# A change to a kernel

A Trainium2 kernel in Tile. Each change is traced through the code before it is run; then its result is given, and at the end why.

## The inputs

From the reference program:

~~~python
D_MODEL = 1024
BATCH = 1
SEQ = 512
DEPTH = 2
HEAD_DIM = 64
N_HEADS_A = D_MODEL // (2 * HEAD_DIM)
N_HEADS_B = D_MODEL // (2 * HEAD_DIM)
N_HEADS_DIFF = D_MODEL // (2 * HEAD_DIM)
DILATED_CONFIGS = ((128, 1), (512, 4), (2048, 16))
WINDOW_Q_BLOCK = 128
MOBA_BLOCK = 256
MOBA_TOPK = 3
MOBA_Q_CHUNK = 32
DIFF_Q_BLOCK = 128
ROPE_THETA = 500000.0
ROPE_DIM = HEAD_DIM // 4
D_FF = -(-(8 * D_MODEL) // (3 * 256)) * 256
NORM_EPS = 1e-5
ATTN_SCALE = HEAD_DIM ** -0.5
NEG_INF = -1e30
kernel_name = 'hybrid_dilated_moba_diffattn_block'
_drawn_inputs = setup_inputs
def setup_inputs(seed: int = 0) -> dict:
    key = jax.random.key(seed)
    ks = jax.random.split(key, 20)
    n_even = (DEPTH + 1) // 2
    n_odd = DEPTH // 2
    w_ab_in = 3 * (N_HEADS_A + N_HEADS_B) * HEAD_DIM
    w_ab_out = (N_HEADS_A + N_HEADS_B) * HEAD_DIM
    w_diff_in = 3 * N_HEADS_DIFF * 2 * HEAD_DIM
    w_diff_out = N_HEADS_DIFF * 2 * HEAD_DIM
    nrm = lambda k, shape, scale: scale * jax.random.normal(k, shape, jnp.float32)
    gain = lambda k, shape: 1.0 + nrm(k, shape, 0.02)
    offset = jax.random.randint(ks[1], (BATCH, 1), 0, 4096, dtype=jnp.int32)
    positions = (offset + jnp.arange(SEQ, dtype=jnp.int32)[None, :]).astype(jnp.int32)
    return {
        'x': nrm(ks[0], (BATCH, SEQ, D_MODEL), 1.0),
        'positions': positions,
        'ab_norm_g': gain(ks[2], (n_even, D_MODEL)),
        'ab_w_in': nrm(ks[3], (n_even, D_MODEL, w_ab_in), D_MODEL ** -0.5),
        'ab_w_out': nrm(ks[4], (n_even, w_ab_out, D_MODEL), w_ab_out ** -0.5),
        'diff_norm_g': gain(ks[5], (n_odd, D_MODEL)),
        'diff_w_in': nrm(ks[6], (n_odd, D_MODEL, w_diff_in), D_MODEL ** -0.5),
        'diff_w_out': nrm(ks[7], (n_odd, w_diff_out, D_MODEL), w_diff_out ** -0.5),
        'diff_lambda_q1': nrm(ks[8], (n_odd, HEAD_DIM), 0.1),
        'diff_lambda_k1': nrm(ks[9], (n_odd, HEAD_DIM), 0.1),
        'diff_lambda_q2': nrm(ks[10], (n_odd, HEAD_DIM), 0.1),
        'diff_lambda_k2': nrm(ks[11], (n_odd, HEAD_DIM), 0.1),
        'diff_subln_g': gain(ks[12], (n_odd, 2 * HEAD_DIM)),
        'ffn_norm_g': gain(ks[13], (DEPTH, D_MODEL)),
        'ffn_w_gate': nrm(ks[14], (DEPTH, D_MODEL, D_FF), D_MODEL ** -0.5),
        'ffn_w_up': nrm(ks[15], (DEPTH, D_MODEL, D_FF), D_MODEL ** -0.5),
        'ffn_w_down': nrm(ks[16], (DEPTH, D_FF, D_MODEL), D_FF ** -0.5),
        'final_norm_g': gain(ks[17], (D_MODEL,)),
    }
def setup_inputs(seed=0):
    import zlib
    import numpy as np
    out = dict(_drawn_inputs(seed))
    spreads = {}
    factors = {'ab_norm_g': 5.784,
     'diff_norm_g': 3.022,
     'diff_lambda_k1': 8.0,
     'diff_lambda_q2': 8.0,
     'diff_subln_g': 31.992,
     'final_norm_g': 8.283,
     'ffn_norm_g': 6.635}
    for name, (base, spread) in spreads.items():
        noise = np.random.default_rng([zlib.crc32(name.encode()), seed]).standard_normal(out[name].shape)
        drawn = base * np.exp(spread * noise) if base else spread * noise
        out[name] = __import__('jax').numpy.asarray(drawn.astype(out[name].dtype))
    for name, factor in factors.items():
        out[name] = (out[name] * factor).astype(out[name].dtype)
    return out
~~~

## The kernel

This version passes the check below. Parts that the changes do not touch are left out, as marked.

~~~python
import math
from contextlib import ExitStack
import numpy as np
import concourse.bass as bass
import concourse.tile as tile
from concourse import mybir
from concourse._compat import with_exitstack
F32 = mybir.dt.float32
F32R = mybir.dt.float32r
BF = mybir.dt.bfloat16
I32 = mybir.dt.int32
AF = mybir.ActivationFunctionType
OP = mybir.AluOpType
PSUM = bass.MemoryType.PSUM
D = 1024
S = 512
DH = 64
DFF = 2816
NC = D // 128
NF = DFF // 128
EPS = 1e-5
LAM0 = 0.8 - 0.6 * math.exp(-0.3)
BIG = 1e30
MAGIC = 12582912.0
def _parts(x, bits):
    out = []
    for b in bits:
        e = math.floor(math.log2(abs(x)))
        q = 2.0 ** (e - b + 1)
        p = math.floor(x / q) * q
        out.append(p)
        x -= p
    out.append(x)
    return out
class Buf:
    __slots__ = ("tag", "seq", "t", "slot", "ops", "left", "end", "tok")
    def __init__(self, tag, seq):
        self.tag, self.seq, self.t, self.slot = tag, seq, None, None
        self.ops, self.left, self.end, self.tok = [], 0, 0.0, {}
class Op:
    __slots__ = ("i", "alts", "fn", "pred", "succ", "bufs", "dma", "rank", "boost", "wait", "ready", "done")
    def __init__(self, i, alts, fn, dma):
        self.i, self.alts, self.fn, self.dma = i, alts, fn, dma
        self.pred, self.succ, self.bufs = set(), [], []
        self.rank = self.wait = 0.0
        self.ready = {e: 0.0 for e, _ in alts}
        self.done = None
        self.boost = 0.0
class Sched:
    def __init__(self, tags, scopes):
        self.tags, self.scopes = tags, scopes
        self.ops, self.queue = [], {t: [] for t in tags}
        self.boost = 0.0
    def buf(self, tag):
        b = Buf(tag, len(self.queue[tag]))
        self.queue[tag].append(b)
        return b
    def op(self, alts, fn, r=(), w=(), dma=0):
        o = Op(len(self.ops), alts, fn, dma)
        o.boost = self.boost
        self.ops.append(o)
        for toks, wr in ((r, False), (w, True)):
            for b, k in toks:
                if not b.ops or b.ops[-1] is not o:
                    b.ops.append(o)
                    o.bufs.append(b)
                lw, rd = b.tok.get(k, (None, []))
                if lw is not None and lw is not o:
                    o.pred.add(lw)
                if wr:
                    o.pred.update(x for x in rd if x is not o)
                    b.tok[k] = (o, [])
                else:
                    rd.append(o)
                    b.tok[k] = (lw, rd)
        return o
    def run(self, opened, emit):
# ... lines 78 to 122 left out
        while n_done < len(ops):
# ... lines 124 to 164 left out
            cost = dict(o.alts)[e]
            if o.dma:
                eng[e] = st + cost
                dma_free = max(dma_free, st + cost + 600) + o.dma / 360.0
                end = dma_free + 900
            else:
# ... lines 171 to 176 left out
            for s_ in o.succ:
                for x, _ in s_.alts:
                    s_.ready[x] = max(s_.ready[x], end + (0.0 if o.dma else lat(e, x)))
                s_.wait -= 1
                if s_.wait == 0:
                    for x, _ in s_.alts:
                        av[x].append(s_)
            for b in o.bufs:
                b.left -= 1
                b.end = max(b.end, end)
                sc = self.tags[b.tag][0]
                scope_left[sc] -= 1
                scope_end[sc] = max(scope_end.get(sc, 0.0), end)
                if b.left == 0:
                    free[b.tag].append((b.end + LAT, b.slot))
        return max(eng.values())
ORDER = ("Q0 Q1 A0 V1 Q2 A1 Q3 A2 V2 Q4 A3 Q5 A4 Q6 A5 Q7 V3 A6 A7",
         "Q0 V1 Q1 A0 Q2 A1 Q3 A2 V2 Q4 A3 Q5 A4 Q6 A5 Q7 V3 A6 A7")
LAT = 150.0
XTRA = (3, 4)
CUTS = [(0, 256), (256, 256)]
BST = [0.0, 20000.0]
SQB = 5000.0
TB = 5000.0
PB = 20000.0
FE = "V"
WARM = 8
LATS = {"TT": 0.0, "TA": 197.0, "TV": 197.0, "AT": 240.0, "VT": 202.0, "GT": 202.0, "VV": 127.0, "AA": 143.0,
        "VA": 128.0, "AV": 142.0}
def lat(a, b):
    return LATS.get(a + b, 150.0)
SLACK = 20.0
def vtt(n, extra=0):
    return 66 + n / 0.96 + 64 * extra
def vts(n, extra=0):
    return 66 + n / 1.92 + 64 * extra
def gtt(n):
    return 150 + 2.1 * n
def act(n, extra=0, psum=False):
    return (51 if psum else 93) + n * 0.833 + 93 * extra
@with_exitstack
def trunk(ctx, tc, xT, pos, consts_in, gv, lamv, wv0, wqk0, wo0, wgu0, wd0, wv1, wqk1, wo1, wgu1, wd1, out):
    nc = tc.nc
    V, A, G, T = nc.vector, nc.scalar, nc.gpsimd, nc.tensor
    E = {"V": V, "A": A, "G": G, "T": T}
    AT, FF = (1, 3), (2, 4)
    tags = {}
    shapes = {}
    def tag(name, shape, dt, n, scope=0):
        tags[name] = (scope, n)
        shapes[name] = (shape, dt)
    R5 = [128, 512]
    tag("h", [128, NC, 512], F32, 1)
    tag("xo", [128, NC, 2, 512], F32R, 1)
    tag("ck", R5, F32, 1)
    tag("sk", R5, F32, 1)
    tag("acc", R5, F32, 1)
    tag("sq", R5, F32, 2)
    tag("wraw", [128, 1024], F32, 2)
    tag("whl", [128, 2, 1024], F32R, 4)
    tag("cc", [128, 640], F32, 1)
    tag("onesr", [128, 128], F32R, 1)
    tag("gvt", [128, 73], F32, 1)
    tag("ones", [128, 1], F32, 1)
    tag("small", [128, 48], F32, 1)
    tag("gap", [128, 48], F32, 1)
    tag("set", None, None, 1)
    for n, c in (("g", 3), ("s", 2), ("t", 2), ("o", 1)):
        tag("ps_" + n, R5, F32, c)
    for L in range(2):
        sc = AT[L]
        for n, shp, dt, c in (("v", [128, 4, 2, 256], F32R, 2), ("sh", R5, F32, 2), ("a", R5, F32, 2),
                              ("kk", [128, 2, 512], F32R, 4), ("qs", R5, F32R, 4), ("lg", R5, F32, 4),
                              ("pt", [128, 2, 1664], F32R, 2), ("of", R5, F32, 1),
                              ("ot", [128, 2, 512], F32R, 8), ("col", [128, 4], F32, 8)):
            tag(f"{n}{L}", shp, dt, c, sc)
        if L == 1:
            tag("ss1", [128, 2, 512], F32R, 1, sc)
        else:
            tag("ma0", R5, F32, 1, sc)
        sc = FF[L]
        for n, shp, dt, c in (("ht", [128, 2, 512], F32R, NF), ("rbc", R5, F32, 1), ("gs", R5, F32, 3),
                              ("us", R5, F32, 3)):
            tag(f"{n}{L}", shp, dt, c, sc)
    tag("fo", [128, 2, 256], F32, 4, 4)
    S_ = Sched(tags, None)
    op, buf = S_.op, S_.buf
    def dma(dst, src, r, w, nbytes):
        op([("S", 520)], lambda e: nc.sync.dma_start(dst(), src()), r, w, dma=nbytes)
    def copy(e_alts, out_, in_, n, r, w, scale=1.0, extra=0, psum=False):
        alts = []
        for e in e_alts:
            alts.append((e, act(n, extra, psum) if e == "A" else (vtt(n, extra) if psum else vts(n, extra))))
        def fn(e):
            sc = scale() if callable(scale) else scale
            if e == "A":
                A.activation(out_(), in_(), AF.Copy, scale=sc)
            elif isinstance(sc, float) and sc == 1.0:
                V.tensor_copy(out_(), in_())
            else:
                V.tensor_scalar(out_(), in_(), sc, None, OP.mult)
        op(alts, fn, r, w)
    def tt(e_alts, out_, a, b, o, n, r, w):
        op([(e, vtt(n) if e == "V" else gtt(n)) for e in e_alts],
           lambda e: E[e].tensor_tensor(out_(), a(), b(), o), r, w)
    def stt(out_, a, s, b, o0, o1, n, r, w):
        op([("V", vtt(n, 1))], lambda e: V.scalar_tensor_tensor(out_(), a(), s(), b(), o0, o1), r, w)
    def ts(out_, a, s1, s2, o0, o1, n, r, w):
        def fn(e):
            V.tensor_scalar(out_(), a(), s1() if callable(s1) else s1, s2, o0, *([o1] if o1 is not None else []))
        op([("V", vts(n))], fn, r, w)
    def func(out_, in_, f, n, r, w, scale=1.0, bias=None, accum=None, extra=0):
        def fn(e):
            kw = {}
            if bias is not None:
                kw["bias"] = bias()
            if accum is not None:
                kw["accum_out"] = accum()
            A.activation(out_(), in_(), f, scale=scale, **kw)
        op([("A", act(n, extra))], fn, r, w)
    def mm(out_, l, r_, n, start, stop, r, w, cost=None):
        op([("T", cost or max(256, n) / 2.4 + 3)],
           lambda e: T.matmul(out_(), l(), r_(), start=start, stop=stop), r, w)
    def tr(out_, in_, r, w):
        op([("T", 108)], lambda e: T.transpose(out_(), in_(), ident()), r + [(cc, None)], w)
    h, xo, cc, gvt = buf("h"), buf("xo"), buf("cc"), buf("gvt")
    ones, onesr, ck, sk = buf("ones"), buf("onesr"), buf("ck"), buf("sk")
    acc, sm, st_ = buf("acc"), buf("small"), buf("set")
    def ident():
        return cc.t[:, 0:128]
    SET = [(st_, None)]
    def table_set(name):
        op([("A", 1300)], lambda e: A.preload_act_table_set(name), (), SET)
    rcol = lambda i: sm.t[:, i:i + 1]
    RC = [(sm, ("rcol", 0))]
    def slab(src, n, pieces=1, alts="VG"):
        raw, w = buf("wraw"), buf("whl")
        m = n // pieces
        for k in range(pieces):
            cs_ = slice(k * m, k * m + m)
            dma(lambda cs_=cs_: raw.t[:, cs_], lambda cs_=cs_: src[:, cs_], (), [(raw, k)], m * 512)
            copy("A", lambda cs_=cs_: w.t[:, 0, cs_], lambda cs_=cs_: raw.t[:, cs_], m, [(raw, k)], [(w, (0, k))])
            tt(alts, lambda cs_=cs_: w.t[:, 1, cs_], lambda cs_=cs_: raw.t[:, cs_],
               lambda cs_=cs_: w.t[:, 0, cs_].bitcast(F32), OP.subtract, m, [(raw, k), (w, (0, k))], [(w, (1, k))])
        return w
    def slab_acc(src):
        raw, w = buf("wraw"), buf("whl")
        dma(lambda: raw.t, lambda: src, (), [(raw, 0)], 1024 * 512)
        copy("A", lambda: w.t[:, 0, :], lambda: raw.t, 1024, [(raw, 0)], [(w, (0, 0))])
        copy("A", lambda: w.t[:, 1, :], lambda: raw.t, 1024, [(raw, 0)], [(w, (1, 0))], scale=-1.0)
        op([("G", 1100)], lambda e: G.dma_start(w.t[:, 1, :], src, accum_op=OP.add), [(w, (1, 0))], [(w, (1, 0))],
           dma=2 * 1024 * 512)
        return w
    def slab_in(src, tag_):
        raw, w = buf("wraw"), [buf(tag_), buf(tag_)]
        dma(lambda: raw.t, lambda: src, (), [(raw, 0)], 1024 * 512)
        for k in range(2):
            cs_ = slice(k * 512, k * 512 + 512)
            split(lambda k=k: w[k].t[:, 0, :], lambda k=k: w[k].t[:, 1, :], lambda cs_=cs_: raw.t[:, cs_], 512,
                  [(raw, 0)], (w[k], (0, 0)), (w[k], (1, 0)))
        return w
    def split(hi, lo, src, n, r, thi, tlo, alts="VG"):
        copy("A", hi, src, n, r, [thi])
        tt(alts, lo, src, lambda: hi().bitcast(F32), OP.subtract, n, r + [thi], [tlo])
    def operand(c, gi):
        g = lambda: gvt.t[:, gi * 8 + c:gi * 8 + c + 1]
        copy("A", lambda: xo.t[:, c, 0, :], lambda: h.t[:, c, :], 512, [(h, c), (gvt, None)], [(xo, (c, 0))],
             scale=g, extra=1)
        stt(lambda: xo.t[:, c, 1, :], lambda: h.t[:, c, :], g, lambda: xo.t[:, c, 0, :].bitcast(F32),
            OP.mult, OP.subtract, 512, [(h, c), (xo, (c, 0)), (gvt, None)], [(xo, (c, 1))])
    def square(c, alts):
        if c == 0:
            func(lambda: acc.t, lambda: h.t[:, c, :], AF.Square, 512, [(h, c)], [(acc, None)])
        else:
            sq = buf("sq")
            func(lambda: sq.t, lambda: h.t[:, c, :], AF.Square, 512, [(h, c)], [(sq, None)])
            tt(alts, lambda: acc.t, lambda: acc.t, lambda: sq.t, OP.add, 512, [(sq, None)], [(acc, None)])
    def mm3(p, w, j, x, c, start, stop, t0=0, tn=512):
        if isinstance(w, list):
            w, j = w[j // 4], j % 4
        wh = lambda: w.t[:, 0, j * 128:(j + 1) * 128]
        wl = lambda: w.t[:, 1, j * 128:(j + 1) * 128]
        xh, th, xl, tl = x(c)
        P = [(p, None)]
        po, sl = (lambda: p.t[:, :tn]), slice(t0, t0 + tn)
        mm(po, wh, lambda: xh()[:, sl], tn, start, False, [(w, (0, 0)), th], P)
        mm(po, wh, lambda: xl()[:, sl], tn, False, False, [(w, (0, 0)), tl], P)
        mm(po, wl, lambda: xh()[:, sl], tn, False, stop, [(w, (1, 0)), th], P)
    def xop(c):
        return (lambda: xo.t[:, c, 0, :]), (xo, (c, 0)), (lambda: xo.t[:, c, 1, :]), (xo, (c, 1))
    def rstd_cols():
        p = buf("ps_s")
        for i in range(4):
            mm(lambda i=i: p.t[:, i:i + 1], lambda i=i: acc.t[:, i * 128:(i + 1) * 128], lambda: ones.t, 1, True, True,
               [(acc, None), (ones, None)], [(p, i)], cost=110)
        newton(lambda: p.t[:, 0:4], [(p, i) for i in range(4)], 0, 4)
    def newton(src, r, c0, n):
        col = lambda k: (lambda: sm.t[:, k + c0:k + c0 + n])
        key = lambda k: (sm, (k, c0))
        ms, y, t = col(4), col(8), col(12)
        if isinstance(src, list):
            for i, s_ in enumerate(src):
                ts(lambda i=i: ms()[:, i:i + 1], s_, 1.0 / D, EPS, OP.mult, OP.add, 1, [r[i]], [key("ms")])
        else:
            ts(ms, src, 1.0 / D, EPS, OP.mult, OP.add, n, r, [key("ms")])
        func(y, ms, AF.Ln, n, [key("ms")] + SET, [key("y")])
        func(y, y, AF.Exp, n, SET, [key("y")], scale=-0.5)
        stt(t, y, lambda: -0.5, y, OP.mult, OP.mult, n, [key("y")], [key("t")])
        tt("V", t, t, ms, OP.mult, n, [key("ms")], [key("t")])
        stt(col(0), t, lambda: 1.5, y, OP.add, OP.mult, n, [key("t"), key("y")], [(sm, ("rcol", c0))])
    def rstd_rows(L):
        rbc = buf(f"rbc{L}")
        p = buf("ps_s")
        for i in range(4):
            mm(lambda i=i: p.t[:, i * 128:(i + 1) * 128], lambda i=i: rcol(i).to_broadcast([128, 128]), ident, 1,
               True, True, RC + [(cc, None)], [(p, None)], cost=220)
        copy("A", lambda: rbc.t, lambda: p.t, 512, [(p, None)], [(rbc, None)], psum=True)
        return rbc
    def rope_angles():
        pool = [buf("a0"), buf("sh0")]
        n = [0]
        def t_():
            i = n[0] % 32
            n[0] += 1
            b, k = pool[i // 16], i % 16
            return (lambda: b.t[:, k * 32:(k + 1) * 32]), [(b, k)]
        def rnd(x, m):
            y, z = t_(), t_()
            ts(y[0], x[0], m, None, OP.add, None, 32, x[1], y[1])
            ts(z[0], y[0], m, None, OP.subtract, None, 32, y[1], z[1])
            return z
        def st3(a, s, b, op1=OP.add):
            y = t_()
            stt(y[0], a[0], lambda: s, b[0], OP.mult, op1, 32, a[1] + b[1], y[1])
            return y
        def scal(x, s):
            y = t_()
            ts(y[0], x[0], s, None, OP.mult, None, 32, x[1], y[1])
            return y
        f8 = lambda ap: ap.rearrange("p (a f) -> p a f", f=8)
        pi_ = buf("posi")
        S_.boost = PB
        dma(lambda: pi_.t, lambda: pos, (), [(pi_, None)], 2048)
        S_.boost = 1e6
        pf = (lambda: sm.t[:, 16:20]), [(sm, "pf")]
        op([("V", 70)], lambda e: V.tensor_copy(pf[0](), pi_.t), [(pi_, None)], pf[1])
        ang = t_()
        op([("V", 100)], lambda e: V.tensor_tensor(f8(ang[0]()), pf[0]().unsqueeze(2).to_broadcast([128, 4, 8]),
                                                   f8(gvt.t[:, 41:73]), OP.mult), pf[1] + [(gvt, None)], ang[1])
        turns = []
        r = ang
        for e in (24, 16):
            q = rnd(r, MAGIC * 2.0 ** e)
            r2 = t_()
            tt("V", r2[0], r[0], q[0], OP.subtract, 32, r[1] + q[1], r2[1])
            r = r2
            dgt = scal(q, 2.0 ** -e)
            f = (2.0 ** e / (2 * math.pi)) % 1.0
            fh = round(f * 65536) / 65536
            u = scal(dgt, fh)
            u = st3(rnd(u, MAGIC), -1.0, u)
            turns.append(st3(dgt, f - fh, u))
        w = t_()
        tt("V", w[0], turns[0][0], turns[1][0], OP.add, 32, turns[0][1] + turns[1][1], w[1])
        w = st3(rnd(w, MAGIC), -1.0, w)
        k = rnd(scal(r, 1.0 / (2 * math.pi)), MAGIC)
# ... lines 443 to 452 left out
        cosc, sinc = (lambda: cs.t[:, 0:32]), (lambda: cs.t[:, 32:64])
        func(sinc, rc[0], AF.Sin, 32, rc[1] + SET, [(cs, "s")])
        ab = st3(rc, -1.0, rc, OP.max)
        cr = t_()
        ts(cr[0], ab[0], -1.0, math.pi / 2, OP.mult, OP.add, 32, ab[1], cr[1])
        func(cosc, cr[0], AF.Sin, 32, cr[1] + SET, [(cs, "c")])
        op([("A", 1300)], lambda e: A.preload_act_table_set("natural_log_exp_and_others"),
           [(cs, "s"), (cs, "c")], SET)
    def rope_tables(L):
        for (dst, c0, key) in ((ck, 0, "c"), (sk, 32, "s")):
            e_ = buf(f"sh{L}")
            v4 = lambda e_=e_: e_.t.rearrange("p (a x) -> p a x", x=128)
            op([("G", 400)], lambda e, v4=v4, key=key: G.memset(v4(), 1.0 if key == "c" else 0.0), (), [(e_, None)])
            src = lambda c0=c0: cs.t[:, c0:c0 + 32].rearrange("p (a f) -> p a f", f=8)
            for b in (0, 64):
                for o_, sg in ((0, -1.0), (8, 1.0)):
                    sgn = sg if key == "s" else 1.0
                    ts(lambda b=b, o_=o_, v4=v4: v4()[:, :, b + o_:b + o_ + 8], src, sgn, None, OP.mult, None, 32,
                       [(cs, key)], [(e_, None)])
            for i in range(4):
                ts(lambda i=i, v4=v4: v4()[:, i, :], lambda i=i, v4=v4: v4()[:, i, :], lambda i=i: rcol(i), None,
                   OP.mult, None, 128, RC, [(e_, None)])
            p = buf("ps_t")
            for i in range(4):
                tr(lambda i=i, p=p: p.t[:, i * 128:(i + 1) * 128], lambda i=i, v4=v4: v4()[:, i, :], [(e_, None)],
                   [(p, None)])
            copy("A", lambda dst=dst: dst.t, lambda p=p: p.t, 512, [(p, None)], [(dst, None)], psum=True)
    swap = [(i + 8) % 16 if i < 16 else i for i in range(32)]
    def mixer(L, wv, wqk, wo, gi_next):
        vt = {}
        def vgroup(g, first=False, mid=None):
            pieces = 4 if first else 1
            ws = [slab(wv[g, s], 1024, pieces) if first else slab_acc(wv[g, s]) for s in range(2)]
            v = buf(f"v{L}")
            vt[2 * g], vt[2 * g + 1] = (v, 0), (v, 1)
            ps = {}
            def gemm(tb, c):
                if c == 0:
                    ps[tb] = buf("ps_o" if first and tb == 3 else "ps_g")
                p = ps[tb]
                P = [(p, None)]
                w, j = ws[c // 4], c % 4
                k = j * pieces // 4
                wh = lambda: w.t[:, 0, j * 256:(j + 1) * 256]
                wl = lambda: w.t[:, 1, j * 256:(j + 1) * 256]
                xh = lambda: xo.t[:, c, 0, tb * 128:(tb + 1) * 128]
                xl = lambda: xo.t[:, c, 1, tb * 128:(tb + 1) * 128]
                po = lambda: p.t[:, :256]
                mm(po, xh, wh, 256, c == 0, False, [(xo, (c, 0)), (w, (0, k))], P)
                mm(po, xl, wh, 256, False, False, [(xo, (c, 1)), (w, (0, k))], P)
                mm(po, xh, wl, 256, False, c == NC - 1, [(xo, (c, 0)), (w, (1, k))], P)
            def evac(tb):
                p = ps[tb]
                P = [(p, None)]
                dv = 64 if L == 0 else 128
                vz = lambda: v.t[:, tb].rearrange("p q (x z d) -> p (q x) z d", z=2, d=dv)
                hi = lambda: vz()[:, :, 0, :]
                lo = lambda: vz()[:, :, 1, :]
                src = lambda: p.t[:, :256].rearrange("p (q d) -> p q d", d=dv)
                sc = lambda: rcol(tb)
                copy("A", hi, src, 256, P + RC, [(v, (tb, 0))], scale=sc, extra=1, psum=True)
                stt(lo, src, sc, lambda: hi().bitcast(F32), OP.mult, OP.subtract, 256,
                    P + RC + [(v, (tb, 0))], [(v, (tb, 1))])
            if first:
                for c in range(NC):
                    for tb in range(4):
                        gemm(tb, c)
                mid()
            for tb in range(4):
                if not first:
                    for c in range(NC):
                        gemm(tb, c)
                if g == 0 and (tb == 0):
                    S_.boost = TB
                    rstd_cols()
                    S_.boost = 0.0
                evac(tb)
        def qk_gemm(i):
            w = slab(wqk[i], 1024) if L + i == 0 else slab_acc(wqk[i])
            p = buf("ps_s" if L + i == 0 else "ps_g")
            for c in range(NC):
                mm3(p, w, c, xop, c, c == 0, c == NC - 1)
            return p
        def qk_rope(p):
            P = [(p, None)]
            sh, a = buf(f"sh{L}"), buf(f"a{L}")
            op([("V", vtt(512))], lambda e: V.stream_shuffle(sh.t, p.t, swap), P, [(sh, None)])
            tt("V", lambda: a.t, lambda: p.t, lambda: ck.t, OP.mult, 512, P + [(ck, None)], [(a, None)])
            tt("GV", lambda: sh.t, lambda: sh.t, lambda: sk.t, OP.mult, 512, [(sk, None)], [(sh, None)])
            tt("GV", lambda: a.t, lambda: a.t, lambda: sh.t, OP.add, 512, [(sh, None)], [(a, None)])
            return a
        def stack(a, b, hi, lo, thi, tlo, alts="V"):
            own = lambda: a.t[b * 64:b * 64 + 64]
            split(hi, lo, own, 512, [(a, None)], thi, tlo, alts)
        def pair_qk(i):
            q, k = [], []
            half = [slice(0, 64), slice(64, 128)]
            a = qk_rope(early.pop() if early else qk_gemm(2 * i))
            for b in range(2):
                t = buf(f"qs{L}")
                stack(a, b, lambda t=t, b=b: t.t[half[b]], lambda t=t, b=b: t.t[half[1 - b]], (t, 0), (t, 1))
                q.append(t)
            a = qk_rope(qk_gemm(2 * i + 1))
            for b in range(2):
                t = buf(f"kk{L}")
                stack(a, b, lambda t=t, b=b: t.t[half[b], 0], lambda t=t, b=b: t.t[half[1 - b], 0], (t, 0), (t, 1))
                for z in range(2):
                    dma(lambda t=t, b=b, z=z: t.t[half[b ^ 1 ^ z], 1].bitcast(F32),
                        lambda t=t, b=b, z=z: t.t[half[b ^ z], 0].bitcast(F32), [(t, z)], [(t, 2 + z)], 2 ** 17)
                k.append(t)
            return q, k
        ot = {}
        mask_b = (lambda: cc.t[:, 128:640]), (cc, None)
        mask_a = (lambda: ma.t), (ma, None)
        def logits(q, k, i, mask):
            w = (i + 1) * 128
            p, lg, col = buf("ps_s"), buf(f"lg{L}"), buf(f"col{L}")
            P = [(p, None)]
            for z in range(2):
                mm(lambda: p.t[:, :w], lambda: q.t[:, i * 128:i * 128 + 128], lambda z=z: k.t[:, z, :w], w,
                   z == 0, z == 1, [(q, 0), (q, 1), (k, 2 * z), (k, 2 * z + 1)], P)
            op([("V", vtt(w) + 10)], lambda e: V.tensor_tensor_reduce(
                lg.t[:, :w], p.t[:, :w], mask[0]()[:, 512 - w:], -0.125, 3.0e38, OP.add, OP.min,
                col.t[:, 0:1]), P + [mask[1]], [(lg, None), (col, 0)])
            func(lambda: lg.t[:, :w], lambda: lg.t[:, :w], AF.Exp, w, SET + [(col, 0)], [(lg, None), (col, 1)],
                 scale=-1.0, bias=lambda: col.t[:, 0:1], accum=lambda: col.t[:, 1:2], extra=2)
            op([("V", 76)], lambda e: V.reciprocal(col.t[:, 2:3], col.t[:, 1:2]), [(col, 1)], [(col, 2)])
            return lg, col
        def transposes(lg, i, pt):
            p = buf("ps_t")
            P = [(p, None)]
            w = (i + 1) * 128
            for j in range(i + 1):
                tr(lambda j=j: p.t[:, j * 128:j * 128 + 128], lambda j=j: lg.t[:, j * 128:j * 128 + 128],
                   [(lg, None)], P)
            p3 = lambda: p.t[:, :w].rearrange("p (j c) -> p j c", c=128)
            def dst(z):
                t = pt.t[:, z, i * 128:i * 128 + 128]
                return bass.AP(tensor=t.tensor, offset=t.offset, ap=[list(t.ap[0]), [384, i + 1], [1, 128]])
# ... lines 592 to 618 left out
        def att_diff(hp, q2, k2):
            pt = buf(f"pt{L}")
            for i in range(4):
# ... lines 622 to 630 left out
                transposes(l0, i, pt)
            po = buf("ps_o")
            v, q = vt[hp]
            for j in range(4):
                for z, s in ((0, 0), (0, 1), (1, 0)):
                    mm(lambda j=j: po.t[:, j * 128:], lambda j=j, z=z: v.t[:, j, q, z * 128:z * 128 + 128],
                       lambda j=j, s=s: pt.t[:, s, j * 512:j * 384 + 512], 512 - 128 * j,
                       j == 0 and z + s == 0, j == 3 and z == 1,
                       [(v, (j, z))] + [(pt, (i, s)) for i in range(j, 4)], [(po, None)])
            o, sq, ss, y = buf(f"of{L}"), buf("sq"), buf("ss1"), buf("sq")
            func(lambda: sq.t, lambda: po.t, AF.Square, 512, [(po, None)], [(sq, None)])
            copy("A", lambda: o.t, lambda: po.t, 512, [(po, None), (sm, "gsub")], [(o, None)],
                 scale=lambda: sm.t[:, 21:22], extra=1, psum=True)
            split(lambda: ss.t[:, 0, :], lambda: ss.t[:, 1, :], lambda: sq.t, 512, [(sq, None)], (ss, 0), (ss, 1))
            pr = buf("ps_o")
            for z in range(2):
                mm(lambda: pr.t, lambda: onesr.t, lambda z=z: ss.t[:, z, :], 512, z == 0, z == 1,
                   [(ss, z), (onesr, None)], [(pr, None)])
            eps = lambda: sm.t[:, 42:43]
            func(lambda: y.t, lambda: pr.t, AF.Ln, 512, [(pr, None), (sm, "eps")] + SET, [(y, None)],
                 scale=1.0 / 128, bias=eps, extra=1)
            func(lambda: y.t, lambda: y.t, AF.Exp, 512, SET, [(y, None)], scale=-0.5)
            func(lambda: sq.t, lambda: y.t, AF.Square, 512, [(y, None)], [(sq, None)])
            tt("GV", lambda: o.t, lambda: o.t, lambda: y.t, OP.mult, 512, [(y, None)], [(o, None)])
            func(lambda: y.t, lambda: pr.t, AF.Identity, 512, [(pr, None), (sm, "eps")], [(y, None)],
                 scale=1.0 / 128, bias=eps, extra=1)
            tt("VG", lambda: sq.t, lambda: sq.t, lambda: y.t, OP.mult, 512, [(y, None)], [(sq, None)])
            stt(lambda: o.t, lambda: sq.t, lambda: -3.0, lambda: o.t, OP.add, OP.mult, 512, [(sq, None)], [(o, None)])
            t = ot[hp] = buf(f"ot{L}")
            split(lambda: t.t[:, 0, :], lambda: t.t[:, 1, :], lambda: o.t, 512, [(o, None)], (t, 0), (t, 1))
        att = att_plain if L == 0 else att_diff
        early = []
        vgroup(0, L == 0, lambda: early.append(qk_gemm(0)))
        rope_tables(L)
        qk = {}
        for step in ORDER[L].split():
            k, i = step[0], int(step[1])
            if k == "Q":
                qk[i] = pair_qk(i)
            elif k == "V":
                vgroup(i)
            else:
                S_.boost = BST[L]
                att(i, *qk[i])
                S_.boost = 0.0
        for n in range(NC):
            if n in XTRA:
                w = slab_in(wo[n], f"kk{L}")
                p = buf("ps_t")
            else:
                w = slab_acc(wo[n])
                p = buf("ps_g")
            def oop(c):
                t = ot[c]
                return (lambda: t.t[:, 0, :]), (t, 0), (lambda: t.t[:, 1, :]), (t, 1)
            for c in range(NC):
                mm3(p, w, c, oop, c, c == 0, c == NC - 1)
            residual(p, n)
            operand(n, gi_next)
            square(n, "GV")
    def residual(p, n):
        hn = lambda: h.t[:, n, :]
        tt("V", hn, lambda: p.t, hn, OP.add, 512, [(p, None)], [(h, n)])
    def ffn(L, wgu, wd, gi_next):
        rbc = None
# ... lines 696 to 719 left out
        def hop(c):
            t = ht[c]
            return (lambda: t.t[:, 0, :]), (t, 0), (lambda: t.t[:, 1, :]), (t, 1)
        def down(n, ws, p, t0, tn):
            f = 0
            for w, m in ws:
                for j in range(m // 128):
                    mm3(p, w, j, hop, f, f == 0, f == NF - 1, t0, tn)
                    f += 1
        for n in range(NC):
# ... lines 730 to 742 left out
            if gi_next is None:
                copy("A", lambda n=n: h.t[:, n, :], lambda n=n: h.t[:, n, :], 512, [(gvt, None)], [(h, n)],
                     scale=lambda n=n: gvt.t[:, 32 + n:33 + n], extra=1)
    def final(n, ws, down):
        rb = buf("rbc1")
        def part(t0, tn):
# ... lines 749 to 767 left out
            for z in range(2):
                for i in range(nb):
                    mm(lambda i=i, z=z: pr[z].t[:, i * 128:(i + 1) * 128],
                       lambda i=i: sm.t[:, k0 + i:k0 + i + 1].to_broadcast([128, 128]), ident, 1, True, True,
                       [(sm, ("rcol", k0)), (cc, None)], [(pr[z], None)], cost=220)
            copy("A", lambda: rb.t[:, cols], lambda: pr[1].t[:, :tn], tn, [(pr[1], None)], [(rb, t0)], psum=True)
            for c in (0, 4, 2, 6):
                o = buf("fo")
                for z in range(2):
                    src = lambda c=c, z=z: h.t[:, c + z, cols]
                    dst = lambda o=o, z=z: o.t[:, z, :tn]
                    if c + z == n:
                        stt(dst, src, lambda: gvt.t[:, 32 + n:33 + n], lambda: pr[0].t[:, :tn], OP.mult, OP.mult, tn,
                            [(h, (n, t0)), (gvt, None), (pr[0], None)], [(o, z)])
                    elif c == 4:
                        tt("G", dst, src, lambda: rb.t[:, cols], OP.mult, tn, [(h, c + z), (rb, t0)], [(o, z)])
                    else:
                        tt("V", dst, src, lambda: pr[0].t[:, :tn], OP.mult, tn, [(h, c + z), (pr[0], None)], [(o, z)])
                dma(lambda c=c: out[c:c + 2, :, cols].rearrange("c p t -> p c t"), lambda o=o: o.t[:, :, :tn],
                    [(o, 0), (o, 1)], [], tn * 1024)
        for t0, tn in CUTS:
            part(t0, tn)
    tag("cs", [128, 64], F32, 1)
    tag("wz", [128, 512], BF, 1, 1)
    tag("posi", [128, 4], I32, 1)
    tag("lt", [128, 256], F32, 1, 1)
    for t in ("cs", "posi", "lt", "wz"):
        S_.queue[t] = []
    cs = buf("cs")
    wz = buf("wz")
    op([("V", 200)], lambda e: V.memset(wz.t, 0.0), (), [(wz, None)])
    pw = buf("ps_t")
    for _ in range(WARM):
        op([("T", 430)], lambda e: T.matmul(pw.t, wz.t[:, :128], wz.t, start=True, stop=True), [(wz, None)],
           [(pw, None)])
    op([("A", 1300)], lambda e: A.preload_act_table_set("trig_and_small"), (), SET)
    dma(lambda: gvt.t, lambda: gv, (), [(gvt, None)], 73 * 512)
    S_.boost = 1e6
    rope_angles()
    S_.boost = 0.0
    for c in range(NC):
        dma(lambda c=c: h.t[:, c, :], lambda c=c: xT[c], (), [(h, c)], 2 ** 18)
        operand(c, 0)
    S_.boost = SQB
    for c in range(NC):
        square(c, "VG")
    S_.boost = 0.0
    op([("V", 70)], lambda e: V.memset(ones.t, 1.0), (), [(ones, None)])
    op([("V", 70)], lambda e: V.memset(sm.t[:, 42:43], EPS), (), [(sm, "eps")])
    op([("A", 200)], lambda e: A.activation(onesr.t, ones.t.to_broadcast([128, 128]), AF.Copy), [(ones, None)],
       [(onesr, None)])
    ma = buf("ma0")
    dma(lambda: cc.t, lambda: consts_in[:, 512:], (), [(cc, None)], 640 * 512)
    dma(lambda: ma.t, lambda: consts_in[:, :512], (), [(ma, None)], 512 * 512)
    lt = buf("lt")
    dma(lambda: lt.t.rearrange("p (a d) -> p a d", d=64),
        lambda: bass.AP(tensor=lamv.tensor, offset=lamv.offset, ap=[[0, 128], [64, 4], [1, 64]]), (), [(lt, None)],
        2 ** 17)
    for i in range(2):
        op([("V", 150)], lambda e, i=i: V.tensor_tensor_reduce(
            lt.t[:, 128 * i:128 * i + 64], lt.t[:, 128 * i:128 * i + 64], lt.t[:, 128 * i + 64:128 * i + 128], 1.0, 0.0,
            OP.mult, OP.add, sm.t[:, 22 + i:23 + i]), (), [(lt, None), (sm, ("e", i))])
    func(lambda: sm.t[:, 22:24], lambda: sm.t[:, 22:24], AF.Exp, 2, SET, [(sm, ("e", 0)), (sm, ("e", 1))])
    tt("V", lambda: sm.t[:, 24:25], lambda: sm.t[:, 23:24], lambda: sm.t[:, 22:23], OP.subtract, 1,
       [(sm, ("e", 0)), (sm, ("e", 1))], [(sm, "nl0")])
    ts(lambda: sm.t[:, 20:21], lambda: sm.t[:, 24:25], LAM0, None, OP.subtract, None, 1, [(sm, "nl0")],
       [(sm, "nlam")])
    ts(lambda: sm.t[:, 21:22], lambda: gvt.t[:, 40:41], -0.5 * (1.0 - LAM0), None, OP.mult, None, 1, [(gvt, None)],
       [(sm, "gsub")])
    mixer(0, wv0, wqk0, wo0, 2)
# ... lines 838 to 842 left out
    def open_scope(sc):
        if sc - 1 in stacks and sc > 1:
            stacks.pop(sc - 1).close()
        es = ExitStack()
        sb = es.enter_context(tc.tile_pool(name=f"sb{sc}", bufs=1))
        pp = es.enter_context(tc.tile_pool(name=f"pp{sc}", bufs=1, space=PSUM)) if sc == 0 else None
        for t, (s, n) in tags.items():
            if s == sc:
                for i in range(n):
                    if shapes[t][0] is None:
                        phys[t, i] = "none"
                    else:
                        phys[t, i] = (pp if t.startswith("ps_") else sb).tile(shapes[t][0], shapes[t][1],
# ... lines 856 to 862 left out
def _consts():
    r = np.arange(128)
    rel = 128 * (3 - np.arange(512)[None, :] // 128) + r[:, None] - np.arange(512)[None, :] % 128
    cnt = ((rel >= 0) & (rel <= 128)).astype(np.float64)
    cnt += (rel >= 0) & (rel % 4 == 0)
    cnt += (rel >= 0) & (rel % 16 == 0)
    ma = np.where(cnt > 0, 8.0 * np.log(np.maximum(cnt, 1.0)), -8.0 * BIG)
    mb = np.where(rel >= 0, 0.0, -8.0 * BIG)
    return np.concatenate([ma, np.eye(128), mb], axis=1).astype(np.float32)
def _inv_freq():
    inv = np.float32(500000.0) ** (-np.arange(0, 16, 2, dtype=np.float32) / np.float32(16))
    return np.tile(inv.astype(np.float32)[None, :], (128, 4))
def _cols(w, n):
    k, m = w.shape
    return np.ascontiguousarray(w.reshape(k // 128, 128, m // n, n).transpose(2, 1, 0, 3))
def kernel(**inputs):
# ... lines 879 to 881 left out
    def vblocks(w):
        return _cols(w, 256).reshape(4, 128, 2, 1024).transpose(0, 2, 1, 3)
    def qkblocks(q, k):
        return np.stack([_cols(q, 128), _cols(k, 128)], axis=1).reshape(16, 128, 1024)
# ... lines 886 to 912 left out
    for n in order:
        a = np.ascontiguousarray(arrays[n])
        ins[n] = a
        aps.append(nc.dram_tensor(n, a.shape, mybir.dt.from_np(a.dtype), kind="ExternalInput").ap())
    out = nc.dram_tensor("out", (8, 128, 512), F32, kind="ExternalOutput").ap()
# ... lines 918 to 923 left out
~~~

## The check

Each version is built for the chip and then run in the instruction-level simulator with its race detector on. The run must end, and the outputs must be finite and agree with the reference within bounds. A version can fail by a data race, a semaphore race, a deadlock, NaN or inf, wrong values, a read of memory that it has not written, or a refusal by the build. The simulator fills memory that was never written with NaN and refuses most reads of bytes that still belong to an earlier tile. Tile gives a tile its slot at its first write; tiles of one tag take their slots in the order in which the code first writes them, while other ready work may be reordered; a deadlock over slots is found when the kernel is built.

## Change 1, to the kernel above

~~~diff
--- before.py
+++ after.py
@@ -197,6 +197,8 @@
 CUTS = [(0, 256), (256, 256)]
 BST = [0.0, 20000.0]
 SQB = 5000.0
+OPB = 2e6
+AB = 1e6
 TB = 5000.0
 PB = 20000.0
 FE = "V"
@@ -261,8 +263,9 @@
     tag("fo", [128, 2, 256], F32, 4, 4)
     S_ = Sched(tags, None)
     op, buf = S_.op, S_.buf
-    def dma(dst, src, r, w, nbytes):
-        op([("S", 520)], lambda e: nc.sync.dma_start(dst(), src()), r, w, dma=nbytes)
+    def dma(dst, src, r, w, nbytes, e="S"):
+        op([(e, 520 if e == "S" else 100)], lambda e: (nc.sync if e == "S" else A).dma_start(dst(), src()), r, w,
+           dma=nbytes)
     def copy(e_alts, out_, in_, n, r, w, scale=1.0, extra=0, psum=False):
         alts = []
         for e in e_alts:
@@ -364,8 +367,8 @@
         mm(po, wl, lambda: xh()[:, sl], tn, False, stop, [(w, (1, 0)), th], P)
     def xop(c):
         return (lambda: xo.t[:, c, 0, :]), (xo, (c, 0)), (lambda: xo.t[:, c, 1, :]), (xo, (c, 1))
-    def rstd_cols():
-        p = buf("ps_s")
+    def rstd_cols(pool="ps_s"):
+        p = buf(pool)
         for i in range(4):
             mm(lambda i=i: p.t[:, i:i + 1], lambda i=i: acc.t[:, i * 128:(i + 1) * 128], lambda: ones.t, 1, True, True,
                [(acc, None), (ones, None)], [(p, i)], cost=110)
@@ -416,8 +419,9 @@
         f8 = lambda ap: ap.rearrange("p (a f) -> p a f", f=8)
         pi_ = buf("posi")
         S_.boost = PB
-        dma(lambda: pi_.t, lambda: pos, (), [(pi_, None)], 2048)
-        S_.boost = 1e6
+        dma(lambda: pi_.t, lambda: pos, (), [(pi_, None)], 2048, "A")
+        op([("A", 1300)], lambda e: A.preload_act_table_set("trig_and_small"), [(pi_, "at")], SET)
+        S_.boost = AB
         pf = (lambda: sm.t[:, 16:20]), [(sm, "pf")]
         op([("V", 70)], lambda e: V.tensor_copy(pf[0](), pi_.t), [(pi_, None)], pf[1])
         ang = t_()
@@ -480,27 +484,75 @@
     swap = [(i + 8) % 16 if i < 16 else i for i in range(32)]
     def mixer(L, wv, wqk, wo, gi_next):
         vt = {}
-        def vgroup(g, first=False, mid=None):
-            pieces = 4 if first else 1
-            ws = [slab(wv[g, s], 1024, pieces) if first else slab_acc(wv[g, s]) for s in range(2)]
+        def opening():
+            def piece(ws, c, n):
+                per = 512 // n
+                w, o = ws[c // per], c % per * n
+                return (lambda z: w.t[:, z, o:o + n]), (w, (0, o // 256)), (w, (1, o // 256))
+            def load(src, z, raw, r0, w, n):
+                for o in range(0, 512, n):
+                    at = lambda o=o: raw.t[:, r0 + o:r0 + o + n]
+                    dma(at, lambda o=o: src[:, z * 512 + o:z * 512 + o + n], (), [(raw, r0 + o)], n * 512)
+                    hi, lo = [lambda i=i, o=o: w.t[:, i, o:o + n] for i in range(2)]
+                    keys = [k // 256 for k in range(o, o + n, 256)]
+                    S_.boost = OPB
+                    copy("A", hi, at, n, [(raw, r0 + o)], [(w, (0, k)) for k in keys])
+                    tt("V", lo, at, lambda hi=hi: hi().bitcast(F32), OP.subtract, n,
+                       [(raw, r0 + o)] + [(w, (0, k)) for k in keys], [(w, (1, k)) for k in keys])
+                    S_.boost = 0.0
+            vr, qr, kr = [[buf(t) for _ in range(2)] for t in ("wraw", f"lg{L}", f"lg{L}")]
+            vw = [buf(f"ot{L}") for _ in range(4)]
+            qw, kw = [buf(f"ot{L}") for _ in range(2)], [buf(f"ot{L}") for _ in range(2)]
+            pv = [buf("ps_g"), buf("ps_g"), buf("ps_g"), buf("ps_o")]
+            pq, pk = buf("ps_s"), buf("ps_s")
             v = buf(f"v{L}")
-            vt[2 * g], vt[2 * g + 1] = (v, 0), (v, 1)
+            vt[0], vt[1] = (v, 0), (v, 1)
+            for c in range(NC):
+                entry(c)
+                if c % 2 == 0:
+                    load(wv[0, c // 4], c // 2 % 2, vr[c // 4], c // 2 % 2 * 512, vw[c // 2], 256)
+                if c % 4 == 1:
+                    load(wqk[0], c // 4, qr[c // 4], 0, qw[c // 4], 512)
+                    load(wqk[1], c // 4, kr[c // 4], 0, kw[c // 4], 512)
+                w, th, tl = piece(vw, c, 256)
+                for tb in range(4):
+                    P = [(pv[tb], None)]
+                    po = lambda tb=tb: pv[tb].t[:, :256]
+                    x = lambda z, tb=tb: xo.t[:, c, z, tb * 128:tb * 128 + 128]
+                    for n, (y, z) in enumerate(((0, 0), (1, 0), (0, 1))):
+                        mm(po, lambda y=y, c=c, tb=tb: xo.t[:, c, y, tb * 128:tb * 128 + 128], lambda z=z, w=w: w(z),
+                           256, c + n == 0, c == NC - 1 and n == 2, [(xo, (c, y)), (th, tl)[z]], P)
+                for c_ in ([], [0, 1])[c] if c < 2 else [c]:
+                    for p, ws in ((pq, qw), (pk, kw)):
+                        w, th, tl = piece(ws, c_, 128)
+                        for n, (z, y) in enumerate(((0, 0), (0, 1), (1, 0))):
+                            mm(lambda p=p: p.t, lambda z=z, w=w: w(z), lambda y=y, c_=c_: xo.t[:, c_, y, :], 512,
+                               c_ + n == 0, c_ == NC - 1 and n == 2, [(xo, (c_, y)), (th, tl)[z]], [(p, None)])
+            early.extend((pk, pq))
+            return v, pv
+        def vgroup(g, first=False):
             ps = {}
+            if first:
+                v, ps_ = opening()
+                ps.update(enumerate(ps_))
+            else:
+                ws = [slab_acc(wv[g, s]) for s in range(2)]
+                v = buf(f"v{L}")
+                vt[2 * g], vt[2 * g + 1] = (v, 0), (v, 1)
             def gemm(tb, c):
                 if c == 0:
-                    ps[tb] = buf("ps_o" if first and tb == 3 else "ps_g")
+                    ps[tb] = buf("ps_g")
                 p = ps[tb]
                 P = [(p, None)]
                 w, j = ws[c // 4], c % 4
-                k = j * pieces // 4
                 wh = lambda: w.t[:, 0, j * 256:(j + 1) * 256]
                 wl = lambda: w.t[:, 1, j * 256:(j + 1) * 256]
                 xh = lambda: xo.t[:, c, 0, tb * 128:(tb + 1) * 128]
                 xl = lambda: xo.t[:, c, 1, tb * 128:(tb + 1) * 128]
                 po = lambda: p.t[:, :256]
-                mm(po, xh, wh, 256, c == 0, False, [(xo, (c, 0)), (w, (0, k))], P)
-                mm(po, xl, wh, 256, False, False, [(xo, (c, 1)), (w, (0, k))], P)
-                mm(po, xh, wl, 256, False, c == NC - 1, [(xo, (c, 0)), (w, (1, k))], P)
+                mm(po, xh, wh, 256, c == 0, False, [(xo, (c, 0)), (w, (0, 0))], P)
+                mm(po, xl, wh, 256, False, False, [(xo, (c, 1)), (w, (0, 0))], P)
+                mm(po, xh, wl, 256, False, c == NC - 1, [(xo, (c, 0)), (w, (1, 0))], P)
             def evac(tb):
                 p = ps[tb]
                 P = [(p, None)]
@@ -513,23 +565,18 @@
                 copy("A", hi, src, 256, P + RC, [(v, (tb, 0))], scale=sc, extra=1, psum=True)
                 stt(lo, src, sc, lambda: hi().bitcast(F32), OP.mult, OP.subtract, 256,
                     P + RC + [(v, (tb, 0))], [(v, (tb, 1))])
-            if first:
-                for c in range(NC):
-                    for tb in range(4):
-                        gemm(tb, c)
-                mid()
             for tb in range(4):
                 if not first:
                     for c in range(NC):
                         gemm(tb, c)
                 if g == 0 and (tb == 0):
                     S_.boost = TB
-                    rstd_cols()
+                    rstd_cols("ps_t" if first else "ps_s")
                     S_.boost = 0.0
                 evac(tb)
         def qk_gemm(i):
-            w = slab(wqk[i], 1024) if L + i == 0 else slab_acc(wqk[i])
-            p = buf("ps_s" if L + i == 0 else "ps_g")
+            w = slab_acc(wqk[i])
+            p = buf("ps_g")
             for c in range(NC):
                 mm3(p, w, c, xop, c, c == 0, c == NC - 1)
             return p
@@ -552,7 +599,7 @@
                 t = buf(f"qs{L}")
                 stack(a, b, lambda t=t, b=b: t.t[half[b]], lambda t=t, b=b: t.t[half[1 - b]], (t, 0), (t, 1))
                 q.append(t)
-            a = qk_rope(qk_gemm(2 * i + 1))
+            a = qk_rope(early.pop() if early else qk_gemm(2 * i + 1))
             for b in range(2):
                 t = buf(f"kk{L}")
                 stack(a, b, lambda t=t, b=b: t.t[half[b], 0], lambda t=t, b=b: t.t[half[1 - b], 0], (t, 0), (t, 1))
@@ -660,7 +707,7 @@
             split(lambda: t.t[:, 0, :], lambda: t.t[:, 1, :], lambda: o.t, 512, [(o, None)], (t, 0), (t, 1))
         att = att_plain if L == 0 else att_diff
         early = []
-        vgroup(0, L == 0, lambda: early.append(qk_gemm(0)))
+        vgroup(0, L == 0)
         rope_tables(L)
         qk = {}
         for step in ORDER[L].split():
@@ -800,18 +847,17 @@
     for _ in range(WARM):
         op([("T", 430)], lambda e: T.matmul(pw.t, wz.t[:, :128], wz.t, start=True, stop=True), [(wz, None)],
            [(pw, None)])
-    op([("A", 1300)], lambda e: A.preload_act_table_set("trig_and_small"), (), SET)
-    dma(lambda: gvt.t, lambda: gv, (), [(gvt, None)], 73 * 512)
-    S_.boost = 1e6
+    dma(lambda: gvt.t, lambda: gv, (), [(gvt, None)], 73 * 512, "A")
+    S_.boost = AB
     rope_angles()
     S_.boost = 0.0
-    for c in range(NC):
-        dma(lambda c=c: h.t[:, c, :], lambda c=c: xT[c], (), [(h, c)], 2 ** 18)
+    def entry(c):
+        dma(lambda: h.t[:, c, :], lambda: xT[c], (), [(h, c)], 2 ** 18)
+        S_.boost = OPB
         operand(c, 0)
-    S_.boost = SQB
-    for c in range(NC):
-        square(c, "VG")
-    S_.boost = 0.0
+        S_.boost = SQB
+        square(c, "V")
+        S_.boost = 0.0
     op([("V", 70)], lambda e: V.memset(ones.t, 1.0), (), [(ones, None)])
     op([("V", 70)], lambda e: V.memset(sm.t[:, 42:43], EPS), (), [(sm, "eps")])
     op([("A", 200)], lambda e: A.activation(onesr.t, ones.t.to_broadcast([128, 128]), AF.Copy), [(ones, None)],
~~~

### Trace

**1. Hunks in order.**
- Constants `OPB`, `AB`: scheduling boosts only.
- `dma` gains `e`; "A" issues from the ScalarE queue.
- `rstd_cols(pool)`: the PSUM tag becomes a parameter.
- `rope_angles`: the `pos` load moves to ScalarE. The `trig_and_small` preload moves here, reading `(pi_, "at")` and writing `SET`.
- New `opening()`: takes 2 `wraw`, 4 `lg0`, 8 `ot0`, 3 `ps_g`, 1 `ps_o`, 2 `ps_s`, 1 `v0`. It calls `entry(c)`, loads V/Q0/K0 weights and pushes `(pk, pq)` to `early`.
- `gemm`: always `ps_g`, keys `(0, 0)`, `(1, 0)`.
- `first` loop and `mid()` removed; `rstd_cols` uses `ps_t` when first.
- `qk_gemm`: always `slab_acc` and `ps_g`.
- `pair_qk`: K also pops `early`.
- The `vgroup(0, L == 0)` call loses `mid`.
- Top level: `gv` load on ScalarE; the `h` load, `operand` and `square` move into `entry(c)`.

Left out, and not guessed at: most of `run` (slot assignment, priorities), parts of `open_scope`, `att_plain`, `transposes`, `rope_angles`, `kernel`.

**2. `dma` on "A".** The lambda's `e` is the engine passed at emission, "A", the only alternative. The Trainium skill, "DMA: Bandwidth & Descriptors", states that ACT-issued DMAs are HWDGE like SP's and cannot cast. `gv` into `gvt` and `pos` into `posi` have the same source and destination as before, so no cast is added. Legal.

**3. Table preload.** Does it still precede both `Sin` calls? It writes `SET`, and `func(sinc, ..., rc[1] + SET, ...)` is created later and reads `SET`, so it is a predecessor. The key `(pi_, "at")` has no writer, so it adds no edge; it only makes the op a user of `posi`, a one-buffer tag. The other `SET` readers come after the `natural_log_exp_and_others` preload as before.

**4. V weight loads.** `load(wv[0, c // 4], c // 2 % 2, vr[c // 4], c // 2 % 2 * 512, vw[c // 2], 256)`:
- c=0: `wv[0,0]` columns 0:256 and 256:512, into `vr[0]` 0:512, then `vw[0]`.
- c=2: `wv[0,0]` 512:1024, into `vr[0]` 512:1024, then `vw[1]`.
- c=4: `wv[0,1]` 0:512, into `vr[1]`, then `vw[2]`.
- c=6: `wv[0,1]` 512:1024, then `vw[3]`.

The last raw byte is column 1023 of `[128, 1024]`. Raw keys 0, 256, 512, 768 are distinct.

`piece(vw, c, 256)`: per=2, `w = vw[c // 2]`, o = (c%2)·256. `vblocks` puts chunk c in slab c//4 at columns (c%4)·256.
- c=1: `vw[0]` 256:512 = slab 0, 256:512.
- c=3: `vw[1]` 256:512 = slab 0, 768:1024.
- c=7: `vw[3]` 256:512 = slab 1, 768:1024.

All match. Keys `(0, o // 256)` and `(1, o // 256)` are those `load` writes (`keys` = [0], then [1]). Odd c reads what the load at c−1 wrote.

**5. Q/K weight loads.** They occur at c=1 (z=0, columns 0:512) and c=5 (z=1, columns 512:1024). The raw tile is `lg0` `[128, 512]` F32 with r0=0, an exact fit; keys are [0, 1]. `piece(ws, c_, 128)`: per=4, o=(c_%4)·128, which equals column c_·128 of the 1024-wide block that `mm3` used.

The list `([], [0, 1])[c] if c < 2 else [c]` gives nothing at c=0, then 0 and 1 at c=1, then c.

Which buffer does each chunk read, and when was it loaded?
- c_=0,1 (in trip 1), 2, 3: `qw[0]`, loaded earlier in trip 1 by `c % 4 == 1`.
- c_=5,6,7: `qw[1]`, loaded at c=5 before the matmuls.
- c_=4, in trip 4: `ws[4 // 4]` = `qw[1]`, o=0, keys `(0,0)`, `(1,0)`. In trip 4, `4 % 4 == 1` is false. The load of `qw[1]` and `kw[1]` is created only in trip 5.

The delay that covers c_=0 has no counterpart for c_=4.

**6. What the scheduler makes of c_=4.** In `op`, `lw, rd = b.tok.get(k, (None, []))` returns no writer for `(qw[1], (0,0))`, so the six matmuls get no edge to a load. They are appended as readers by `rd.append(o)`.

In trip 5, `copy("A", hi, at, ..., [(w, (0, k)) for k in keys])` writes that key, and `o.pred.update(x for x in rd if x is not o)` makes those matmuls its predecessors. The `tt` for `(1, 0)` likewise follows the third matmul. The order is therefore fixed: chunk 4's matmuls are emitted before any write of `qw[1]` and `kw[1]` columns 0:128.

There is no cycle. The c_=4 matmuls depend on `xo` chunk 4 and on earlier writers of `pq`/`pk`; the c_=5 matmuls depend on the copy.

**7. What those matmuls read.** `open_scope` makes one tile per tag and slot (`phys[t, i] = ... .tile(...)`). The eight `ot0` buffers of `opening` (`vw` ×4, `qw` ×2, `kw` ×2) are the first of a tag with 8 slots. No buffer precedes them, and with the buffers queued by `seq`, `qw[1]` and `kw[1]` fall on tiles nothing has written. So `w.t[:, 0, 0:128]` is read as the stationary operand from unwritten SBUF.

Should the left-out slot code hand `qw[1]` the slot freed by `vw[0]` after trip 1, it would read V weights and give finite wrong Q0/K0. The printed `free[b.tag].append(...)` places released slots at the end of the list, which does not point that way. Either way, chunk 4's true weights never enter `pq` or `pk`.

**8. Accumulation flags.** For `pv[tb]`, start is at `c + n == 0` and stop at c=7, n=2, and each has its own bank. Products are xh·wh, xl·wh, xh·wl, as in `gemm`. `pq`/`pk` start at c_=0, n=0, each in its own `ps_s` bank. The Trainium skill, "PSUM — Partial Sum Buffer", says a first matmul clears the bits of its own bank only, so the six open groups do not disturb each other. The lambdas bind `c`, `tb`, `w`, `p` and `c_` as defaults; the unbound `x` is unused.

**9. Slots.** `pq` and `pk` hold both `ps_s` slots until `qk_rope`, which needs `ck`, which needs `rcol`. This is why `rstd_cols` takes `ps_t`: buffer 0 is `pw`, buffer 1 is this one, and `rope_tables` takes buffers after both are released. No cycle arises there. The four `lg0` raws fill the 4 slots and are released after their splits. `ot0` slots are released after trip 7, before attention takes new ones. `early.extend((pk, pq))` pops `pq` for Q, then `pk` for K; both orders begin pair 0 first, and at L=1 `early` is empty.

**10. `entry` and removed blocks.** `entry` is defined before `mixer(0, ...)` is called. `operand(c, 0)` precedes the trip's matmuls, and the `gvt` load is created earlier. `square(0)` writes `acc` first; all eight are created before `rstd_cols`. `ones` and `cc` are created before `mixer`. `slab_acc` writes `(0,0)` and `(1,0)`, the keys `gemm` now reads. The removed loop carried only data edges, which `opening` recreates.

**11. Weighing.** One fault holds on every schedule: trip 4 multiplies by `qw[1]` and `kw[1]` before trip 5 loads them, and the write-after-read edge enforces that order. The accesses are ordered, so a race report is unlikely. The first event is a TensorE read of an `ot0` tile never written. NaN in Q0/K0 would follow from the fill, and a build refusal for a tile read before it has a slot is possible, since Tile assigns the slot at the first write. The unwritten read is the cause met first and is the forecast.

Verdict before the run: it reads memory that it has not written, or goes out of bounds (chance of passing: 3 in 100).

### Result

The version read memory that it had not written, or went out of bounds.

~~~text
RuntimeError: Attempt to read data for sbuf tensor ot0_5_121 (id: 52) accessed memory that's uninitialized
~~~

## Trying a fix

Steps 5 to 7 found it. The message's `ot0_5` is slot 5, sixth of the `ot0` buffers: `qw[1]`, after four of `vw` and `qw[0]`. A repair must put chunk 4 behind trip 5's load, for `kw[1]` too; delaying its matmuls keeps the load order.

~~~diff
--- before.py
+++ after.py
@@ -523,5 +523,5 @@
                         mm(po, lambda y=y, c=c, tb=tb: xo.t[:, c, y, tb * 128:tb * 128 + 128], lambda z=z, w=w: w(z),
                            256, c + n == 0, c == NC - 1 and n == 2, [(xo, (c, y)), (th, tl)[z]], P)
-                for c_ in ([], [0, 1])[c] if c < 2 else [c]:
+                for c_ in ([], [c - 1, c])[c % 4] if c % 4 < 2 else [c]:
                     for p, ws in ((pq, qw), (pk, kw)):
                         w, th, tl = piece(ws, c_, 128)
~~~

Trips 0 and 4 now give no Q or K chunk, trips 1 and 5 give two, so each of the eight chunks is multiplied once, in ascending order, after its load. The start flag stays on chunk 0 and the stop flag on chunk 7, and no buffer is added. What remains is a second fault that the early stop hid, such as one in slot release through left-out lines. A pass is likely. Chance of passing: 88 in 100.

The patched version passed the check.

The run confirms that chunk 4 is multiplied after its weights are written and that the check meets no second fault; the patched version was not run on a chip. The patch cures the fault. It gives up only the place of chunk 4's Q and K matmuls in trip 4. By the same reading, loading half 1 by trip 4, with the test `if c % 4 == 1` changed, would mend it too. Matching `ot0_5` to `qw[1]` rests on left-out slot code.

## Why change 1 failed

The deciding rule is in the code: `Sched.op` gives a read an edge only to a writer created earlier. A read created before its load is recorded as a reader, and the load is then ordered behind it. In the kernel above, `qk_gemm` created its load, `w = slab(wqk[i], 1024)`, before any `mm3`, so every chunk's matmuls found their writers. A chip would be harmed (not run): chunk 4 of Q0 and K0 would be multiplied by leftover SBUF bytes instead of its weights.

The trace in hindsight. The forecast was right, by the real cause. Step 5 decided it by running trip 4. Step 6 showed from `op` that the order is forced. One sentence of step 6 is too wide: "before any write" holds plane by plane only, since the third matmul of each group reads key `(1, 0)` and so is ordered before the `tt`, not before the `copy` that writes plane 0. The unwritten reads stand all the same. Step 7 rested on the left-out slot code in `run`; the message settles it, since the tile was uninitialized, not a slot reused from `vw[0]`. The doubts in step 11 are settled too: the build did not refuse, and the read was reported before any NaN. Step 9's slot argument also leaned on left-out code; the patched version keeps those lines and passed.

To carry over. When a load moves inside the loop that consumes it and the scheduler draws edges in creation order, list for each trip the buffer index read and the trip that creates its load. Check the first trip of every new buffer, not only trip 0.
